# A change to a kernel

A Trainium2 kernel in raw Bass for eight cores. Each change is traced through the code before it is run; then its result is given, and at the end why.

## The inputs

From the reference program:

~~~python
D_MODEL = 1024
BATCH = 2
SEQ = 8192
DEPTH = 1
PLE_DIM = 256
D_MIX = D_MODEL
RET_HEADS = 4
RET_HEAD_DIM = 128
RET_WIDTH = RET_HEADS * RET_HEAD_DIM
RET_CHUNK = 128
MLA_HEADS = 8
MLA_NOPE_DIM = 64
MLA_ROPE_DIM = 32
MLA_QK_DIM = MLA_NOPE_DIM + MLA_ROPE_DIM
MLA_V_DIM = 64
MLA_Q_LORA = 384
MLA_KV_LORA = 256
Q_BLOCK = 128
IN_COLS = 4 * RET_WIDTH + MLA_Q_LORA + MLA_KV_LORA + MLA_ROPE_DIM
D_FF = ((8 * D_MODEL // 3 + 255) // 256) * 256
ROPE_BASE = 10000.0
EPS = 1e-6
def setup_inputs(seed: int = 0) -> dict:
    key = jax.random.key(seed)
    ks = jax.random.split(key, 24)
    L = DEPTH
    def nrm(k, shape, fan_in):
        return jax.random.normal(k, shape, jnp.float32) * (fan_in ** -0.5)
    def gain(k, shape):
        return 1.0 + 0.05 * jax.random.normal(k, shape, jnp.float32)
    return {
        "x": jax.random.normal(ks[0], (BATCH, SEQ, D_MODEL), jnp.float32),
        "p": jax.random.normal(ks[1], (DEPTH, BATCH, SEQ, PLE_DIM), jnp.float32),
        "positions": jnp.broadcast_to(jnp.arange(SEQ, dtype=jnp.int32)[None], (BATCH, SEQ)),
        "pre_mix_norm": gain(ks[2], (L, D_MODEL)),
        "w_in": nrm(ks[3], (L, D_MODEL, IN_COLS), D_MODEL),
        "ret_gn_w": gain(ks[4], (L, RET_WIDTH)),
        "mla_q_norm": gain(ks[5], (L, MLA_Q_LORA)),
        "w_uq": nrm(ks[6], (L, MLA_Q_LORA, MLA_HEADS * MLA_QK_DIM), MLA_Q_LORA),
        "mla_kv_norm": gain(ks[7], (L, MLA_KV_LORA)),
        "w_ukv": nrm(ks[8], (L, MLA_KV_LORA, MLA_HEADS * (MLA_NOPE_DIM + MLA_V_DIM)), MLA_KV_LORA),
        "w_o": nrm(ks[9], (L, D_MIX, D_MODEL), D_MIX),
        "post_mix_norm": gain(ks[10], (L, D_MODEL)),
        "pre_ffn_norm": gain(ks[11], (L, D_MODEL)),
        "w_gate": nrm(ks[12], (L, D_MODEL, D_FF), D_MODEL),
        "w_up": nrm(ks[13], (L, D_MODEL, D_FF), D_MODEL),
        "w_down": nrm(ks[14], (L, D_FF, D_MODEL), D_FF),
        "post_ffn_norm": gain(ks[15], (L, D_MODEL)),
        "w_ple_proj": nrm(ks[16], (L, PLE_DIM, D_MODEL), PLE_DIM),
        "ple_norm": gain(ks[17], (L, D_MODEL)),
        "w_ple_gate": nrm(ks[18], (L, D_MODEL, D_MODEL), D_MODEL),
        "b_ple_gate": 0.02 * jax.random.normal(ks[19], (L, D_MODEL), jnp.float32),
    }
~~~

## The kernel

This version passes the check below. Parts that the changes do not touch are left out, as marked.

~~~python
import contextlib
import math
import numpy as np
import concourse.bass as bass
import concourse.mybir as mybir
from concourse.bass_utils import run_bass_kernel_spmd
F32 = mybir.dt.float32
BF16 = mybir.dt.bfloat16
I32 = mybir.dt.int32
AF = mybir.ActivationFunctionType
ALU = mybir.AluOpType
D = 1024
S = 8192
NBLK = 64
NG = 8
NCH = 16
NOWN = 16
INC = 2720
DFF = 2816
NFC = 22
EPS = 1e-6
PI = math.pi
RET_LOGG = [math.log(1.0 - 2.0 ** (-5.0 - h)) for h in range(4)]
SM_SCALE = 1.0 / math.sqrt(96.0)
ACOLS = 53184
class Arena:
    def __init__(self, tile, ncols):
        self.t = tile
        self.n = ncols
        self.top = 0
    def f32(self, cols):
        off = self.top
        self.top += cols
        assert self.top <= self.n, ("arena overflow", self.top, self.n)
        return self.t[:, off:off + cols]
    def bf(self, cols):
        return self.f32((cols + 1) // 2).bitcast(BF16)[:, 0:cols]
    def i32(self, cols):
        return self.f32(cols).bitcast(I32)
class Chain:
    def __init__(self, e, sem, start=0):
        self.e = e
        self.sem = sem
        self.n = start
    def mark(self, ins):
        ins.then_inc(self.sem, 1)
        self.n += 1
    def settle(self):
        self.e.wait_ge(self.sem, self.n)
def build_program():
    nc = bass.Bass("TRN2", target_bir_lowering=False)
    def din(name, shape, dt=F32):
        return nc.dram_tensor(name, shape, dt, kind="ExternalInput").ap()
    x_all = din("x_all", [S, D])
    x_turned = din("x_turned", [NCH, 128, 8, 512])
    p_own = din("p_own", [NOWN * 128, 256])
    pos_all = din("pos_all", [128, NBLK], I32)
    chunk_end = din("chunk_end", [128, 8])
    before = din("before", [128, 8])
    amask = din("amask", [128, 8 * 256])
    rope_inv = din("rope_inv", [128, 80])
    pre_mix_norm = din("pre_mix_norm", [D])
    w_in = din("w_in", [D, INC])
    ret_gn_w = din("ret_gn_w", [512])
    mla_q_norm = din("mla_q_norm", [384])
    w_uq = din("w_uq", [384, 768])
    mla_kv_norm = din("mla_kv_norm", [256])
    w_ukv = din("w_ukv", [256, 1024])
    w_o = din("w_o", [D, D])
    post_mix_norm = din("post_mix_norm", [D])
    pre_ffn_norm = din("pre_ffn_norm", [D])
    w_gate = din("w_gate", [D, DFF])
    w_up = din("w_up", [D, DFF])
    w_down = din("w_down", [DFF, D])
    post_ffn_norm = din("post_ffn_norm", [D])
    w_ple_proj = din("w_ple_proj", [256, D])
    ple_norm = din("ple_norm", [D])
    w_ple_gate = din("w_ple_gate", [D, D])
    b_ple_gate = din("b_ple_gate", [D])
    out = nc.dram_tensor("out", [NOWN * 128, D], F32, kind="ExternalOutput").ap()
    hs = nc.dram_tensor("hs", [NOWN * 128, D], F32, kind="Internal").ap()
    hnd = nc.dram_tensor("hnd", [NOWN * 128, D], BF16, kind="Internal").ap()
    end = nc.dram_tensor("end", [NOWN * 128, D], F32, kind="Internal").ap()
    es = contextlib.ExitStack()
    def sem(name):
        return es.enter_context(nc.semaphore(name))
    A = Arena(es.enter_context(nc.sbuf_tensor("arena", [128, ACOLS], F32))[:, :], ACOLS)
    PS = es.enter_context(nc.psum_tensor("ps", [128, 4096], F32))[:, :]
    banks = [PS[:, i * 512:(i + 1) * 512] for i in range(8)]
    pairs = [PS[:, i * 1024:(i + 1) * 1024] for i in range(4)]
    cv = Chain(None, sem("v_self"))
    ca = Chain(None, sem("a_self"))
    cg = Chain(None, sem("g_self"))
    ident = A.bf(128)
    identf = A.f32(128)
    cmask = A.bf(128)
    ones_t = A.f32(128)
    epsc = A.f32(1)
    gam = A.f32(512)
    inv_m = A.f32(16)
    stat = A.f32(64)
    junk = A.bf(1024)
    pos_own_f = A.f32(NOWN)
    m_carry = A.top
    ckvnT = A.bf(2 * S)
    cqnT = A.bf(3 * 2048)
    KT_A = A.bf(S)
    retT = A.bf(4 * 2048)
    m_ph12 = A.top
    ck3 = ckvnT.rearrange("p (k t) -> p k t", k=2)
    cq3 = cqnT.rearrange("p (k t) -> p k t", k=3)
    rt3 = retT.rearrange("p (k t) -> p k t", k=4)
    w_in_sb = A.bf(8 * INC)
    w_in3 = w_in_sb.rearrange("p (k n) -> p k n", k=8)
    pmn = A.f32(8)
    XT = [A.bf(4096).rearrange("p (k t) -> p k t", k=8) for _ in range(2)]
    XS = [A.f32(1024) for _ in range(2)]
    KT1 = [A.f32(512) for _ in range(2)]
    KT2 = [A.f32(512) for _ in range(2)]
    QT1 = A.f32(512)
    QT2 = A.f32(512)
    KB = [A.bf(512) for _ in range(4)]
    VE0 = [A.bf(512) for _ in range(2)]
    VE = [None] + [A.bf(512) for _ in range(3)]
    VM = [None] + [A.bf(512) for _ in range(3)]
    qb = A.bf(512)
    qkT = A.bf(1024)
    PT = A.bf(512)
    yn = A.f32(512)
    SGT = [A.f32(512) for _ in range(2)]
    ro = A.bf(512)
    CS = [A.f32(640) for _ in range(2)]
    TA, TB = QT1[:, 0:320], QT2[:, 0:320]
    TC_, TD = A.f32(320), A.f32(320)
    TI = TC_.bitcast(I32)
    pos_i = A.i32(NBLK)
    pos_f = A.f32(NBLK)
    inv80 = A.f32(80)
    che = A.f32(8)
    bef = A.f32(8)
    dk = A.f32(32)
    gg = A.f32(8)
    xss = A.f32(NBLK)
    xv = A.f32(NBLK)
    xr2 = A.f32(NBLK)
    xsd = A.f32(NBLK)
    xr = A.f32(NBLK)
    xep = A.f32(NBLK)
    css = A.f32(NBLK)
    csd = A.f32(NBLK)
    crc = A.f32(NBLK)
    qst = A.f32(3 * NCH)
    dkr = [A.f32(16) for _ in range(2)]
    geps = [A.f32(4) for _ in range(2)]
    gnst = A.f32(48)
    Rst = A.f32(512)
    Tt = A.f32(512)
    Rsel = A.bf(512)
    ckvn = [A.bf(1024) for _ in range(2)]
    krs = [A.f32(128) for _ in range(2)]
    kr1 = A.f32(128)
    kr2 = A.f32(128)
    krst = A.bf(4 * 96)
    cqn = A.bf(384)
    ckv_f32 = ckvnT.bitcast(F32)
    stg0 = [ckv_f32[:, i * INC:(i + 1) * INC] for i in range(3)]
    w_in_src = w_in.rearrange("(k p) n -> p k n", p=128)
    dk4 = dk.rearrange("p (a s h) -> p a s h", a=2, s=4)
    gg3 = gg.rearrange("p (a h) -> p a h", a=2)
    che3 = che.rearrange("p (a s) -> p a s", a=2)
    krst3 = krst.rearrange("p (s d) -> p s d", s=4)
    def trig_args(e, mark, settle, posf, nb, half, inv, T):
        n = nb * half
        Aa, Bb, Cc, Dd = [t[:, 0:n] for t in T]
        Bi = Bb.bitcast(I32)
        a3 = Aa.rearrange("p (b j) -> p b j", b=nb)
        mark(e.tensor_tensor(out=a3, in0=posf.unsqueeze(2).to_broadcast([128, nb, half]),
                             in1=inv.unsqueeze(1).to_broadcast([128, nb, half]), op=ALU.mult))
        settle()
        mark(e.tensor_scalar(out=Bi, in0=Aa, scalar1=1.0 / (2 * PI), scalar2=None, op0=ALU.mult))
        settle()
        mark(e.tensor_copy(out=Cc, in_=Bi))
        settle()
        mark(e.scalar_tensor_tensor(out=Aa, in0=Cc, scalar=-2 * PI, in1=Aa, op0=ALU.mult, op1=ALU.add))
        settle()
        mark(e.tensor_scalar(out=Bb, in0=Aa, scalar1=PI, scalar2=-2 * PI, op0=ALU.is_gt, op1=ALU.mult))
        mark(e.tensor_scalar(out=Dd, in0=Aa, scalar1=PI / 2, scalar2=None, op0=ALU.add))
        settle()
        mark(e.tensor_tensor(out=Cc, in0=Aa, in1=Bb, op=ALU.add))
        settle()
        mark(e.tensor_scalar(out=Cc, in0=Cc, scalar1=-PI, scalar2=PI, op0=ALU.max, op1=ALU.min))
        mark(e.tensor_scalar(out=Bb, in0=Dd, scalar1=PI, scalar2=-2 * PI, op0=ALU.is_gt, op1=ALU.mult))
        settle()
        mark(e.tensor_tensor(out=Dd, in0=Dd, in1=Bb, op=ALU.add))
        settle()
        return e.tensor_scalar(out=Dd, in0=Dd, scalar1=-PI, scalar2=PI, op0=ALU.max, op1=ALU.min)
    def trig(e, nb, half, T, Cf, Sf):
        n = nb * half
        C3 = Cf.rearrange("p (b j) -> p b j", b=nb)
        S3 = Sf.rearrange("p (b j) -> p b j", b=nb)
        c3 = T[3][:, 0:n].rearrange("p (b j) -> p b j", b=nb)
        s3 = T[2][:, 0:n].rearrange("p (b j) -> p b j", b=nb)
        e.activation(out=C3[:, :, 0:half], in_=c3, func=AF.Sin)
        e.activation(out=C3[:, :, half:2 * half], in_=c3, func=AF.Sin)
        e.activation(out=S3[:, :, 0:half], in_=s3, func=AF.Sin, scale=-1.0)
        return e.activation(out=S3[:, :, half:2 * half], in_=s3, func=AF.Sin)
    NB = NBLK
    d_misc, d_pos = sem("d_misc"), sem("d_pos")
    d_w0 = [sem("d_w0_%d" % i) for i in range(3)]
    d_xT = [sem("d_xT%d" % i) for i in range(2)]
    d_x = [sem("d_x%d" % i) for i in range(2)]
    g_const, a_const, v_const, a_w, v_w, v_pos = sem("g_const"), sem("a_const"), sem("v_const"), sem("a_w"), sem("v_w"), sem("v_pos")
    g_trig, a_trig, a_sx, v_st, a_sd, v_xr = sem("g_trig"), sem("a_trig"), sem("a_sx"), sem("v_st"), sem("a_sd"), sem("v_xr")
    p_rk, p_rv, p_ck, p_rq, p_rg, p_cq = sem("p_rk"), sem("p_rv"), sem("p_ck"), sem("p_rq"), sem("p_rg"), sem("p_cq")
    v_rk, v_ve, v_vm, v_ck, v_rq, v_cqn, v_pt = (sem("v_rk"), sem("v_ve"), sem("v_vm"), sem("v_ck"), sem("v_rq"),
                                                 sem("v_cqn"), sem("v_pt"))
    a_rc, a_rcq, a_sg, a_tc, a_tk, a_qk, a_gn, a_cq, a_ro = (sem("a_rc"), sem("a_rcq"), sem("a_sg"), sem("a_tc"), sem("a_tk"),
                                                             sem("a_qk"), sem("a_gn"), sem("a_cq"), sem("a_ro"))
    g_kb, g_qb, g_kr, g_T, g_ro, v_R = sem("g_kb"), sem("g_qb"), sem("g_kr"), sem("g_T"), sem("g_ro"), sem("v_R")
    p_u, p_tc, p_tk, p_y, p_tq, p_s, p_tcq, p_tro = (sem("p_u"), sem("p_tc"), sem("p_tk"), sem("p_y"), sem("p_tq"), sem("p_s"),
                                                     sem("p_tcq"), sem("p_tro"))
    v_gn, v_yn = sem("v_gn"), sem("v_yn")
    def ve_of(n):
        return VE0[(n // 4) % 2] if n % 4 == 0 else VE[n % 4]
    def sp_stage1(e):
        e.dma_start(out=inv80, in_=rope_inv).then_inc(d_misc, 16)
        e.dma_start(out=inv_m, in_=rope_inv[:, 64:80]).then_inc(d_misc, 16)
        e.dma_start(out=pmn, in_=pre_mix_norm.rearrange("(k p) -> p k", p=128), allow_slow_non_contiguous=True).then_inc(d_misc, 16)
        e.dma_start(out=che, in_=chunk_end).then_inc(d_misc, 16)
        e.dma_start(out=bef, in_=before).then_inc(d_misc, 16)
        e.dma_start(out=pos_i, in_=pos_all).then_inc(d_pos, 16)
        for k in range(8):
            if k >= 3:
                j = k - 3
                e.wait_ge(a_w if j % 2 == 0 else v_w, j // 2 + 1)
            e.dma_start(out=stg0[k % 3], in_=w_in_src[:, k, :]).then_inc(d_w0[k % 3], 16)
            if k < 2:
                e.dma_start(out=XS[k], in_=x_all[k * 128:(k + 1) * 128, :]).then_inc(d_x[k], 16)
        for n in range(2, NB):
            e.wait_ge(a_sx, n - 1)
            e.dma_start(out=XS[n % 2], in_=x_all[n * 128:(n + 1) * 128, :]).then_inc(d_x[n % 2], 16)
    def pe_stage1(e):
        e.wait_ge(g_const, 1)
        def proj(n, c0, ncols, bank):
            xt = XT[(n // 4) % 2]
            t = slice((n % 4) * 128, (n % 4 + 1) * 128)
            for kc in range(8):
                ins = e.matmul(bank[:, 0:ncols], lhsT=xt[:, kc, t], rhs=w_in3[:, kc, c0:c0 + ncols], start=(kc == 0), stop=(kc == 7))
            return ins
        def project(n):
            c, s = n // 4, n % 4
            if s == 0:
                e.wait_ge(d_xT[c % 2], 16 * (c // 2 + 1))
            if s == 0:
# ... lines 255 to 324 left out
        def retained(c):
            e.wait_ge(a_tk, c + 1)
            e.wait_ge(v_pt, c + 1)
            e.wait_ge(v_R, c + 1)
            for h in range(4):
                hs_ = slice(h * 128, (h + 1) * 128)
                e.matmul(banks[7][:, hs_], lhsT=PT[:, hs_], rhs=VE0[c % 2][:, hs_], start=True, stop=False)
                ins = e.matmul(banks[7][:, hs_], lhsT=qkT[:, hs_], rhs=Rsel[:, hs_], start=False, stop=True)
            ins.then_inc(p_y, 1)
        def turn_qk(c):
            t6 = banks[6].bitcast(BF16)
            if c >= 1:
                e.wait_ge(a_tc, c)
            e.wait_ge(g_qb, c + 1)
            e.wait_ge(g_kb, 4 * c + 1)
            for h in range(4):
                e.transpose(out=t6[:, h * 128:(h + 1) * 128], in_=qb[:, h * 128:(h + 1) * 128], identity=ident)
            for h in range(4):
                ins = e.transpose(out=t6[:, 512 + h * 128:512 + (h + 1) * 128], in_=KB[0][:, h * 128:(h + 1) * 128], identity=ident)
            ins.then_inc(p_tq, 1)
        def inner(c):
            e.wait_ge(v_ck, 4 * c + 2)
            e.wait_ge(a_qk, c + 1)
            for h in range(4):
                hs_ = slice(h * 128, (h + 1) * 128)
                ins = e.matmul(banks[0][:, hs_], lhsT=qkT[:, 512 + h * 128:512 + (h + 1) * 128], rhs=qkT[:, hs_], start=True, stop=True)
            ins.then_inc(p_s, 1)
        def turn_cq(c):
            t6 = banks[6].bitcast(BF16)
            e.wait_ge(a_qk, c + 1)
            e.wait_ge(v_cqn, c + 1)
            for k in range(3):
                ins = e.transpose(out=t6[:, k * 128:(k + 1) * 128], in_=cqn[:, k * 128:(k + 1) * 128], identity=ident)
            ins.then_inc(p_tcq, 1)
        def turn_out(c):
            t6 = banks[6].bitcast(BF16)
            e.wait_ge(a_cq, min(c + 2, NCH))
            e.wait_ge(g_ro, c + 1)
            for h in range(4):
                ins = e.transpose(out=t6[:, h * 128:(h + 1) * 128], in_=ro[:, h * 128:(h + 1) * 128], identity=ident)
            ins.then_inc(p_tro, 1)
# ... lines 366 to 383 left out
        update(NB - 1)
        turn_latent(NCH - 1)
        retained(NCH - 1)
        e.wait_ge(a_tc, NCH)
        turn_out(NCH - 1)
    def act_stage1(e):
        ca.e = e
# ... lines 391 to 396 left out
        def squares(n):
            e.wait_ge(d_x[n % 2], 16 * (n // 2 + 1))
            e.activation(out=XS[n % 2], in_=XS[n % 2], func=AF.Square, accum_out=xss[:, n:n + 1]).then_inc(a_sx, 1)
        def tables(c):
            t = CS[c % 2]
            e.wait_ge(g_trig, c + 1)
            if c >= 2:
                e.wait_ge(v_rk, 4 * c - 4)
                e.wait_ge(v_rq, c - 1)
                e.wait_ge(g_kr, c - 1)
            e.activation(out=t[:, 0:320], in_=TD, func=AF.Sin, scale=-2 * PI)
            e.activation(out=t[:, 320:640], in_=TC_, func=AF.Sin, scale=-2 * PI).then_inc(a_trig, 1)
        def deviation(c):
            e.wait_ge(v_st, c + 1)
            e.activation(out=xsd[:, 4 * c:4 * c + 4], in_=xv[:, 4 * c:4 * c + 4], func=AF.Sqrt).then_inc(a_sd, 1)
# ... lines 412 to 420 left out
        for n in range(NB):
# ... lines 422 to 428 left out
            ca.mark(e.activation(out=junk[:, 0:256], in_=bank[:, 0:256], func=AF.Square, accum_out=css[:, n:n + 1]))
            ca.settle()
            e.activation(out=csd[:, n:n + 1], in_=css[:, n:n + 1], func=AF.Sqrt, bias=xep[:, n:n + 1], scale=1.0 / 256).then_inc(a_rc, 1)
            if s == 0:
                e.wait_ge(p_cq, c + 1)
                ca.mark(e.activation(out=junk[:, 0:384], in_=banks[1][:, 0:384], func=AF.Square, accum_out=qst[:, 3 * c:3 * c + 1]))
                ca.settle()
                e.activation(out=qst[:, 3 * c + 1:3 * c + 2], in_=qst[:, 3 * c:3 * c + 1], func=AF.Sqrt, bias=xep[:, n:n + 1], scale=1.0 / 384).then_inc(a_rcq, 1)
                e.wait_ge(v_xr, c + 1)
                if c >= 2:
                    e.wait_ge(g_ro, c - 1)
                e.activation(out=SGT[c % 2], in_=banks[0], func=AF.Silu, scale=xr[:, n:n + 1]).then_inc(a_sg, 1)
                if c + 1 < NCH:
                    tables(c + 1)
                if c >= 1:
                    e.wait_ge(p_tc, c)
                    e.copy(out=ck3[:, :, (c - 1) * 512:c * 512], in_=banks[6].bitcast(BF16).rearrange("p (k t) -> p k t", k=2)).then_inc(a_tc, 1)
                    e.wait_ge(p_tk, c)
                    e.copy(out=KT_A[64:96, (c - 1) * 512:c * 512], in_=banks[7].bitcast(BF16)[64:96, 0:512]).then_inc(a_tk, 1)
            if n + 6 < NB:
                squares(n + 6)
            if s == 1:
                e.wait_ge(p_tq, c + 1)
                e.copy(out=qkT, in_=banks[6].bitcast(BF16)).then_inc(a_qk, 1)
            if s == 2:
                if c + 1 < NCH:
                    deviation(c + 1)
                e.wait_ge(p_tcq, c + 1)
                e.copy(out=cq3[:, :, c * 128:(c + 1) * 128], in_=banks[6].bitcast(BF16)[:, 0:384].rearrange("p (k t) -> p k t", k=3)).then_inc(a_cq, 1)
            if s == 3 and c >= 1:
                e.wait_ge(p_tro, c)
                e.copy(out=rt3[:, :, (c - 1) * 128:c * 128], in_=banks[6].bitcast(BF16)[:, 0:512].rearrange("p (k t) -> p k t", k=4)).then_inc(a_ro, 1)
        c = NCH
        e.wait_ge(p_tc, c)
        e.copy(out=ck3[:, :, (c - 1) * 512:c * 512], in_=banks[6].bitcast(BF16).rearrange("p (k t) -> p k t", k=2)).then_inc(a_tc, 1)
        e.wait_ge(p_tk, c)
        e.copy(out=KT_A[64:96, (c - 1) * 512:c * 512], in_=banks[7].bitcast(BF16)[64:96, 0:512]).then_inc(a_tk, 1)
        e.wait_ge(v_gn, c)
        e.activation(out=gnst[:, 36:40], in_=gnst[:, 32:36], func=AF.Sqrt).then_inc(a_gn, 1)
        e.wait_ge(p_tro, c)
        e.copy(out=rt3[:, :, (c - 1) * 128:c * 128], in_=banks[6].bitcast(BF16)[:, 0:512].rearrange("p (k t) -> p k t", k=4)).then_inc(a_ro, 1)
    def dve_stage1(e):
        cv.e = e
        e.wait_ge(d_pos, 16)
        e.wait_ge(d_misc, 80)
        cv.mark(e.tensor_copy(out=pos_f, in_=pos_i))
        cv.mark(e.tensor_scalar(out=inv80, in0=inv80, scalar1=1.0 / (2 * PI), scalar2=None, op0=ALU.mult))
        cv.settle()
        e.tensor_copy(out=pos_own_f, in_=pos_f.rearrange("p (c s) -> p c s", s=4)[:, :, 0]).then_inc(v_pos, 1)
        e.wait_ge(a_const, 1)
        e.tensor_scalar(out=dk, in0=dk, scalar1=128.0 ** -0.5, scalar2=None, op0=ALU.mult)
        e.tensor_scalar(out=gg, in0=gg, scalar1=EPS, scalar2=None, op0=ALU.mult).then_inc(v_const, 1)
        def row_stats(c):
            q = slice(4 * c, 4 * c + 4)
            a = c % 2
            e.wait_ge(a_sx, 4 * c + 4)
            e.wait_ge(v_const, 1)
            if c >= 2:
                e.wait_ge(v_ve, 4 * c - 4)
                e.wait_ge(v_gn, c - 1)
            cv.mark(e.tensor_scalar(out=xv[:, q], in0=xss[:, q], scalar1=1.0 / 1024, scalar2=EPS, op0=ALU.mult, op1=ALU.add))
            cv.settle()
            cv.mark(e.reciprocal(out=xr2[:, q], in_=xv[:, q]))
            cv.mark(e.tensor_scalar(out=xep[:, q], in0=xv[:, q], scalar1=EPS, scalar2=None, op0=ALU.mult))
            cv.mark(e.tensor_scalar(out=geps[a], in0=gg3[:, a, :], scalar1=xv[:, 4 * c:4 * c + 1], scalar2=None, op0=ALU.mult))
            cv.settle()
            e.tensor_tensor(out=dkr[a].rearrange("p (s h) -> p s h", s=4), in0=dk4[:, a, :, :], in1=xr2[:, q].unsqueeze(2).to_broadcast([128, 4, 4]),
                            op=ALU.mult).then_inc(v_st, 1)
        def row_scale(c):
            q = slice(4 * c, 4 * c + 4)
            e.wait_ge(a_sd, c + 1)
            e.reciprocal(out=xr[:, q], in_=xsd[:, q]).then_inc(v_xr, 1)
        def rope_products(src, t, s, T1, T2):
            s4 = src.rearrange("p (h a d) -> p h a d", h=4, a=2)
            b4 = T2.rearrange("p (h a d) -> p h a d", h=4, a=2)
            C = t[:, s * 80:s * 80 + 64]
            Sn = t[:, 320 + s * 80:320 + s * 80 + 64]
            e.tensor_tensor(out=T1.rearrange("p (h d) -> p h d", h=8), in0=src.rearrange("p (h d) -> p h d", h=8),
                            in1=C.unsqueeze(1).to_broadcast([128, 8, 64]), op=ALU.mult)
            e.scalar_tensor_tensor(out=b4[:, :, 0, :], in0=s4[:, :, 1, :], scalar=-1.0, in1=Sn.unsqueeze(1).to_broadcast([128, 4, 64]), op0=ALU.mult, op1=ALU.mult)
            return e.tensor_tensor(out=b4[:, :, 1, :], in0=s4[:, :, 0, :], in1=Sn.unsqueeze(1).to_broadcast([128, 4, 64]), op=ALU.mult)
        def group_stats(c):
            e.wait_ge(p_y, c + 1)
            if c >= 1:
                e.wait_ge(v_yn, c)
            cv.settle()
            for h in range(4):
                cv.mark(e.bn_stats(out=gnst[:, h * 6:(h + 1) * 6], in_=banks[7][:, h * 128:(h + 1) * 128]))
            cv.settle()
            for h in range(4):
                cv.mark(e.bn_aggr(out=gnst[:, 24 + 2 * h:26 + 2 * h], in_=gnst[:, h * 6:(h + 1) * 6]))
            cv.settle()
            e.tensor_tensor(out=gnst[:, 32:36], in0=gnst[:, 24:32].rearrange("p (h t) -> p h t", h=4)[:, :, 1], in1=geps[c % 2], op=ALU.add).then_inc(v_gn, 1)
        def group_norm(c):
            e.wait_ge(a_gn, c + 1)
            cv.mark(e.reciprocal(out=gnst[:, 40:44], in_=gnst[:, 36:40]))
            if c >= 1:
                e.wait_ge(g_ro, c)
            cv.settle()
            for h in range(4):
                ins = e.tensor_scalar(out=yn[:, h * 128:(h + 1) * 128], in0=banks[7][:, h * 128:(h + 1) * 128],
                                      scalar1=gnst[:, 24 + 2 * h:25 + 2 * h], scalar2=gnst[:, 40 + h:41 + h], op0=ALU.subtract, op1=ALU.mult)
            ins.then_inc(v_yn, 1)
        def carry_on(c):
            e.wait_ge(p_u, 4 * c + 4)
            e.wait_ge(g_T, c + 1)
            if c >= 1:
                e.wait_ge(p_y, c)
            e.tensor_tensor(out=Rsel, in0=Tt, in1=banks[5], op=ALU.add)
            e.tensor_tensor(out=Rst, in0=Tt, in1=banks[4], op=ALU.add).then_inc(v_R, 1)
        for k in range(1, 8, 2):
            e.wait_ge(d_w0[k % 3], 16 * (k // 3 + 1))
            e.tensor_scalar(out=w_in3[:, k, :], in0=stg0[k % 3], scalar1=pmn[:, k:k + 1], scalar2=None, op0=ALU.mult).then_inc(v_w, 1)
        row_stats(0)
        row_scale(0)
        for n in range(NB):
            c, s = n // 4, n % 4
            t = CS[c % 2]
            rk, rv, ck = [banks[((0, 6, 9, 13)[s] + i) % 4] for i in range(3)]
            e.wait_ge(a_trig, c + 1)
            e.wait_ge(p_rk, n + 1)
            if n >= 2:
                e.wait_ge(g_kb, n - 1)
            rope_products(rk, t, s, KT1[n % 2], KT2[n % 2]).then_inc(v_rk, 1)
            if s == 2 and c >= 1:
                group_norm(c - 1)
            e.wait_ge(p_rv, n + 1)
            e.wait_ge(v_st, c + 1)
            if n >= 4:
                e.wait_ge(p_u, n - 3)
            if s == 0 and c >= 2:
                e.wait_ge(p_y, c - 1)
            e.tensor_tensor(out=ve_of(n).rearrange("p (h d) -> p h d", h=4), in0=rv.rearrange("p (h d) -> p h d", h=4),
                            in1=dkr[c % 2][:, s * 4:s * 4 + 4].unsqueeze(2).to_broadcast([128, 4, 128]), op=ALU.mult).then_inc(v_ve, 1)
            e.wait_ge(a_rc, n + 1)
            cv.mark(e.reciprocal(out=crc[:, n:n + 1], in_=csd[:, n:n + 1]))
            if s >= 1:
                e.wait_ge(v_ve, n + 1)
                e.tensor_scalar(out=VM[s], in0=VE[s], scalar1=bef[:, (c % 2) * 4 + s:(c % 2) * 4 + s + 1], scalar2=None, op0=ALU.mult).then_inc(v_vm, 1)
            if s == 0 and c >= 2:
                e.wait_ge(p_tc, c - 1)
                e.wait_ge(g_kr, c - 1)
            cv.settle()
            e.wait_ge(v_xr, c + 1)
            e.tensor_scalar(out=ckvn[c % 2][:, s * 256:(s + 1) * 256], in0=ck[:, 0:256], scalar1=crc[:, n:n + 1], scalar2=None, op0=ALU.mult)
            e.tensor_scalar(out=krs[c % 2][:, s * 32:(s + 1) * 32], in0=ck[:, 256:288], scalar1=xr[:, n:n + 1], scalar2=None, op0=ALU.mult).then_inc(v_ck, 1)
            if s == 0:
                e.wait_ge(p_rq, c + 1)
                if c >= 1:
                    e.wait_ge(g_qb, c)
                rope_products(banks[3], t, 0, QT1, QT2).then_inc(v_rq, 1)
                e.wait_ge(a_rcq, c + 1)
                cv.mark(e.reciprocal(out=qst[:, 3 * c + 2:3 * c + 3], in_=qst[:, 3 * c + 1:3 * c + 2]))
                if c >= 1:
                    e.wait_ge(p_tcq, c)
                cv.settle()
                e.tensor_scalar(out=cqn, in0=banks[1][:, 0:384], scalar1=qst[:, 3 * c + 2:3 * c + 3], scalar2=None, op0=ALU.mult).then_inc(v_cqn, 1)
                if c >= 1:
                    carry_on(c - 1)
            if s == 1 and c >= 1:
                group_stats(c - 1)
            if s == 2:
                if c + 1 < NCH:
                    row_stats(c + 1)
                e.wait_ge(p_s, c + 1)
                if c >= 1:
                    e.wait_ge(p_y, c)
                e.tensor_tensor(out=PT.rearrange("p (h c) -> p h c", h=4), in0=banks[0].rearrange("p (h c) -> p h c", h=4),
                                in1=cmask.unsqueeze(1).to_broadcast([128, 4, 128]), op=ALU.mult).then_inc(v_pt, 1)
            if s == 3 and c + 1 < NCH:
                row_scale(c + 1)
        carry_on(NCH - 1)
        group_stats(NCH - 1)
        group_norm(NCH - 1)
    def pool_stage1(e):
        cg.e = e
        for c in range(2):
            e.dma_start(out=XT[c], in_=x_turned[c]).then_inc(d_xT[c], 16)
        cg.mark(e.memset(ones_t, 1.0))
        cg.mark(e.memset(epsc, EPS))
        for h in range(4):
            cg.mark(e.memset(gam[:, h * 128:(h + 1) * 128], math.exp(512 * RET_LOGG[h])))
        cg.mark(e.memset(krst, 0.0))
        cg.mark(e.memset(Rst, 0.0))
        cg.settle()
        cg.mark(e.affine_select(out=identf, in_=ones_t, pattern=[[-1, 128]], compare_op=ALU.is_equal, fill=0.0, base=0, channel_multiplier=1))
        cg.mark(e.affine_select(out=cmask, in_=ones_t, pattern=[[1, 128]], compare_op=ALU.is_ge, fill=0.0, base=0, channel_multiplier=-1))
        cg.settle()
        e.tensor_copy(out=ident, in_=identf).then_inc(g_const, 1)
        e.wait_ge(v_pos, 1)
        e.memset(TA, 0.0).then_inc(g_const, 1)
        e.wait_ge(g_const, 2)
        def turns(c):
            if c >= 1:
                e.wait_ge(a_trig, c)
                e.wait_ge(g_qb, c)
            cg.settle()
            cg.mark(e.tensor_tensor(out=TA.rearrange("p (b j) -> p b j", b=4), in0=pos_f[:, 4 * c:4 * c + 4].unsqueeze(2).to_broadcast([128, 4, 80]),
                                    in1=inv80.unsqueeze(1).to_broadcast([128, 4, 80]), op=ALU.mult))
            cg.settle()
            cg.mark(e.tensor_copy(out=TI, in_=TA))
            cg.settle()
            cg.mark(e.tensor_copy(out=TB, in_=TI))
            cg.settle()
            cg.mark(e.tensor_tensor(out=TA, in0=TA, in1=TB, op=ALU.subtract))
            cg.settle()
            cg.mark(e.tensor_scalar(out=TB, in0=TA, scalar1=0.25, scalar2=None, op0=ALU.add))
            cg.mark(e.tensor_scalar(out=TC_, in0=TA, scalar1=0.5, scalar2=None, op0=ALU.is_gt))
            cg.settle()
            cg.mark(e.tensor_scalar(out=TD, in0=TB, scalar1=0.5, scalar2=None, op0=ALU.is_gt))
            cg.mark(e.tensor_tensor(out=TC_, in0=TC_, in1=TA, op=ALU.subtract))
            cg.settle()
            e.tensor_tensor(out=TD, in0=TD, in1=TB, op=ALU.subtract).then_inc(g_trig, 1)
        def rope_key(c):
            t = CS[c % 2]
            k4 = krs[c % 2].rearrange("p (s a d) -> p s a d", s=4, a=2)
            a4 = kr1.rearrange("p (s a d) -> p s a d", s=4, a=2)
            b4 = kr2.rearrange("p (s a d) -> p s a d", s=4, a=2)
            C = t[:, 0:320].rearrange("p (s d) -> p s d", s=4)[:, :, 64:80]
            Sn = t[:, 320:640].rearrange("p (s d) -> p s d", s=4)[:, :, 64:80]
            e.wait_ge(v_ck, 4 * c + 4)
            if c >= 1:
                e.wait_ge(g_kr, c)
            for a in range(2):
                cg.mark(e.tensor_tensor(out=a4[:, :, a, :], in0=k4[:, :, a, :], in1=C, op=ALU.mult))
                cg.mark(e.tensor_tensor(out=b4[:, :, a, :], in0=k4[:, :, 1 - a, :], in1=Sn, op=ALU.mult))
            if c >= 1:
                e.wait_ge(p_tk, c)
            cg.settle()
            e.tensor_tensor(out=krst3[:, :, 64:80], in0=a4[:, :, 0, :], in1=b4[:, :, 0, :], op=ALU.subtract)
            e.tensor_tensor(out=krst3[:, :, 80:96], in0=a4[:, :, 1, :], in1=b4[:, :, 1, :], op=ALU.add).then_inc(g_kr, 1)
        def gated(c):
            e.wait_ge(v_yn, c + 1)
            e.wait_ge(a_sg, c + 1)
            if c >= 1:
                e.wait_ge(p_tro, c)
            e.tensor_tensor(out=ro, in0=yn, in1=SGT[c % 2], op=ALU.mult).then_inc(g_ro, 1)
        turns(0)
        for n in range(NB):
            c, s = n // 4, n % 4
            if s == 0 and c >= 1:
                rope_key(c - 1)
            e.wait_ge(v_rk, n + 1)
            if n >= 4:
                e.wait_ge(p_u, n - 3)
            if s == 0 and c >= 1:
                e.wait_ge(p_tq, c)
            e.tensor_tensor(out=KB[s], in0=KT1[n % 2], in1=KT2[n % 2], op=ALU.add).then_inc(g_kb, 1)
            if s == 0:
                if c >= 1 and c + 1 < NCH:
                    e.wait_ge(p_ck, 4 * c)
                    e.dma_start(out=XT[(c + 1) % 2], in_=x_turned[c + 1]).then_inc(d_xT[(c + 1) % 2], 16)
                e.wait_ge(v_rq, c + 1)
                if c >= 1:
                    e.wait_ge(p_tq, c)
                e.tensor_tensor(out=qb, in0=QT1, in1=QT2, op=ALU.add).then_inc(g_qb, 1)
            if s == 1:
                if c >= 1:
                    e.wait_ge(v_R, c)
                e.tensor_tensor(out=Tt, in0=Rst, in1=gam, op=ALU.mult).then_inc(g_T, 1)
                if c + 1 < NCH:
                    turns(c + 1)
            if s == 2 and c >= 1:
                gated(c - 1)
        rope_key(NCH - 1)
        gated(NCH - 1)
    with nc.Block() as stage1:
        stage1.sync(sp_stage1)
        stage1.tensor(pe_stage1)
        stage1.scalar(act_stage1)
        stage1.vector(dve_stage1)
        stage1.gpsimd(pool_stage1)
    A.top = m_ph12
    mlaT = A.bf(4 * 2048)
    mla3 = mlaT.rearrange("p (k t) -> p k t", k=4)
    w_o_sb = A.bf(8 * 1024)
    w_o3 = w_o_sb.rearrange("p (k n) -> p k n", k=8)
    m_E = A.top
    w_ukv_sb = A.bf(2 * 1024)
    w_ukv3 = w_ukv_sb.rearrange("p (k n) -> p k n", k=2)
    wkv4 = w_ukv_sb.rearrange("p (k h t d) -> p k h t d", k=2, h=8, t=2)
    w_uq_sb = A.bf(3 * 768)
    w_uq3 = w_uq_sb.rearrange("p (k n) -> p k n", k=3)
    wq4 = w_uq_sb.rearrange("p (k h d) -> p k h d", k=3, h=8)
    w_rot = A.bf(3 * 768)
    w_rot3 = w_rot.rearrange("p (k n) -> p k n", k=3)
    wr4 = w_rot.rearrange("p (k h d) -> p k h d", k=3, h=8)
    cosT = A.f32(2048)
    sinT = A.f32(2048)
    u12 = A.f32(1024)
    u1, u2 = u12[:, 0:512], u12[:, 512:1024]
    T4q = [u12[:, i * 256:(i + 1) * 256] for i in range(4)]
    m_E6 = A.top
    KT_B = A.bf(S)
    Vp = A.bf(NBLK * 2 * 66)
    Vp4 = Vp.rearrange("p (b a d) -> p b a d", b=NBLK, a=2)
    kvn = A.f32(2)
    qn = A.f32(3)
    gnw = A.f32(4)
    QT = A.bf(2 * 2048)
    QT3 = QT.rearrange("p (a t) -> p a t", a=2)
    am = A.bf(8 * 256)
    am3 = am.rearrange("p (i q) -> p i q", i=8)
    PTS = [A.bf(1024) for _ in range(3)]
    onrm = A.bf(256)
    o_sb = A.f32(256)
    rden = A.f32(256)
    Cq = A.f32(NOWN * 32)
    Sq = A.f32(NOWN * 32)
    padc = A.f32(96)
    pads = A.f32(96)
    E4 = m_E
    assert m_E6 - m_E == 6 * 1408
    wg3 = A.t[:, m_carry:m_carry + 11264].bitcast(BF16).rearrange("p (k n) -> p k n", k=8)
    wu3 = A.t[:, E4:E4 + 11264].bitcast(BF16).rearrange("p (k n) -> p k n", k=8)
    w_o_src = w_o.rearrange("(k p) n -> p k n", p=128)
    wg_src = w_gate.rearrange("(k p) n -> p k n", p=128)
    wu_src = w_up.rearrange("(k p) n -> p k n", p=128)
    d_wo, d_wg, d_wu, g_wo = sem("d_wo"), sem("d_wg"), sem("d_wu"), sem("g_wo")
    d_aw, d_an = sem("d_aw"), sem("d_an")
    g_rot, g_vp, g_pad = sem("g_rot"), sem("g_vp"), sem("g_pad")
    v_am, v_kv, v_uq, v_rot, v_kb = sem("v_am"), sem("v_kv"), sem("v_uq"), sem("v_rot"), sem("v_kb")
    v_tq, a_tq, v_padd, p_pad, v_cs = sem("v_tq"), sem("a_tq"), sem("v_padd"), sem("p_pad"), sem("v_cs")
    p_kv, a_ev, v_ev = sem("p_kv"), sem("a_ev"), sem("v_ev")
    p_q, a_q, v_q = sem("p_q"), sem("a_q"), sem("v_q")
    p_sc, a_exp, p_pv, p_acc, a_o, v_rd, p_bc, v_on = (sem("p_sc"), sem("a_exp"), sem("p_pv"), sem("p_acc"), sem("a_o"),
                                                       sem("v_rd"), sem("p_bc"), sem("v_on"))
    KTS = [KT_A, KT_B]
    NKV = 48
    steps = []
    for g in range(NG):
        for a in range(2):
            for kp in range(2 * (g + 1)):
                steps.append((g, a, kp))
    NST = len(steps)
    def last(t):
        g, a, kp = steps[t]
        return kp == 2 * (g + 1) - 1
    def sp_stage2(e):
        e.dma_start(out=kvn, in_=mla_kv_norm.rearrange("(k p) -> p k", p=128), allow_slow_non_contiguous=True).then_inc(d_an, 16)
        e.dma_start(out=gnw, in_=ret_gn_w.rearrange("(k p) -> p k", p=128), allow_slow_non_contiguous=True).then_inc(d_an, 16)
        e.dma_start(out=qn, in_=mla_q_norm.rearrange("(k p) -> p k", p=128), allow_slow_non_contiguous=True).then_inc(d_an, 16)
    def pool_stage2(e):
        e.dma_start(out=w_ukv3, in_=w_ukv.rearrange("(k p) n -> p k n", p=128)).then_inc(d_aw, 16)
        e.dma_start(out=w_uq3, in_=w_uq.rearrange("(k p) n -> p k n", p=128)).then_inc(d_aw, 16)
        e.dma_start(out=am, in_=amask).then_inc(d_aw, 16)
        e.memset(w_rot, 0.0).then_inc(g_rot, 1)
        e.memset(padc, 0.0)
        e.memset(pads, 0.0).then_inc(g_pad, 1)
        e.memset(Vp4[:, :, :, 64:65], 1.0).then_inc(g_vp, 1)
        for k in range(0, 8, 4):
            e.dma_start(out=w_o3[:, k:k + 4, :], in_=w_o_src[:, k:k + 4, :]).then_inc(d_wo, 16)
        e.wait_ge(d_wo, 32)
        e.wait_ge(d_an, 48)
        for k in range(4):
            ins = e.tensor_scalar(out=w_o3[:, k, :], in0=w_o3[:, k, :], scalar1=gnw[:, k:k + 1], scalar2=None, op0=ALU.mult)
        ins.then_inc(g_wo, 1)
        e.wait_ge(p_q, 32)
        for k in range(8):
            e.dma_start(out=wg3[:, k, :], in_=wg_src[:, k, :]).then_inc(d_wg, 16)
        e.wait_ge(v_q, 32)
        for k in range(6):
            e.dma_start(out=wu3[:, k, :], in_=wu_src[:, k, :]).then_inc(d_wu, 16)
    def pe_stage2(e):
        for ib in range(NOWN):
            e.wait_ge(v_padd, ib + 1)
            if ib >= 6:
                e.wait_ge(v_cs, ib - 5)
            e.transpose(out=banks[ib % 6][0:96, 0:128], in_=padc, identity=identf)
            e.transpose(out=banks[ib % 6][0:96, 128:256], in_=pads, identity=identf).then_inc(p_pad, 1)
        e.wait_ge(v_kv, 1)
        e.wait_ge(v_rot, 1)
        e.wait_ge(v_am, 1)
        e.wait_ge(g_vp, 1)
        e.wait_ge(v_cs, NOWN)
        def keys_values(hp):
            for u in range(NKV):
                w = hp * NKV + u
                if u >= 6:
                    e.wait_ge(a_ev if w % 2 == 0 else v_ev, (w - 6) // 2 + 1)
                ps = banks[u % 6]
                if u < 32:
                    h, tt = 2 * hp + u // 16, u % 16
                    for kc in range(2):
                        ins = e.matmul(ps[0:64, :], lhsT=w_ukv3[:, kc, h * 128:h * 128 + 64], rhs=ck3[:, kc, tt * 512:(tt + 1) * 512], start=(kc == 0), stop=(kc == 1))
                else:
                    for j in range(4):
                        blk = (u - 32) * 4 + j
                        for kc in range(2):
                            ins = e.matmul(ps[:, j * 128:(j + 1) * 128], lhsT=ck3[:, kc, blk * 128:(blk + 1) * 128], rhs=wkv4[:, kc, 2 * hp:2 * hp + 2, 1, :], start=(kc == 0), stop=(kc == 1))
                ins.then_inc(p_kv, 1)
            e.wait_ge(a_ev, (hp + 1) * NKV // 2)
            e.wait_ge(v_ev, (hp + 1) * NKV // 2)
        def queries(hp):
            for w in range(8):
                h, tt = 2 * hp + w // 4, w % 4
                if w >= 3:
                    e.wait_ge(v_q, hp * 8 + w - 2)
                    e.wait_ge(a_q, hp * 8 + w - 2)
                for ps, wt in ((banks[2 * (w % 3)], w_uq3), (banks[2 * (w % 3) + 1], w_rot3)):
                    for kc in range(3):
                        ins = e.matmul(ps[0:96, :], lhsT=wt[:, kc, h * 96:(h + 1) * 96], rhs=cq3[:, kc, tt * 512:(tt + 1) * 512], start=(kc == 0), stop=(kc == 2))
                ins.then_inc(p_q, 1)
            e.wait_ge(v_q, (hp + 1) * 8)
            e.wait_ge(a_q, (hp + 1) * 8)
        def scores(hp, t):
            g, a, kp = steps[t]
            ps = pairs[t % 3]
            for j in range(4):
                blk = 4 * kp + j
                ins = e.matmul(ps[:, j * 256:(j + 1) * 256], lhsT=KTS[a][0:96, blk * 128:(blk + 1) * 128], rhs=QT3[0:96, a, g * 256:(g + 1) * 256],
                               start=True, stop=(blk < 8 * g))
                if blk >= 8 * g:
                    ins = e.matmul(ps[:, j * 256:(j + 1) * 256], lhsT=ident, rhs=am3[:, blk - 8 * g, :], start=False, stop=True)
            ins.then_inc(p_sc, 1)
        def denominators(r):
            e.wait_ge(v_rd, r + 1)
            e.matmul(banks[6 + r % 2][0:64, 256:512], lhsT=ones_t[64:65, 0:64], rhs=rden[64:65, :], start=True, stop=True).then_inc(p_bc, 1)
        def values(hp, t):
            g, a, kp = steps[t]
            r = 16 * hp + 2 * g + a
            acc = banks[6 + r % 2]
            if kp == 0 and r >= 2:
                e.wait_ge(v_on, r - 1)
            e.wait_ge(a_exp, hp * NST + t + 1)
            for j in range(4):
                blk = 4 * kp + j
                ins = e.matmul(acc[0:65, 0:256], lhsT=Vp4[:, blk, a, 0:65], rhs=PTS[t % 3][:, j * 256:(j + 1) * 256], start=(blk == 0), stop=(blk == 8 * g + 7))
            ins.then_inc(p_pv, 1)
            return r
# ... lines 859 to 978 left out
    def at_f32(off, cols):
        assert off + cols <= ACOLS, ("arena overflow", off + cols)
        return A.t[:, off:off + cols]
    def at_bf(off, cols):
        return at_f32(off, (cols + 1) // 2).bitcast(BF16)[:, 0:cols]
    KA = m_carry + 11264
    RT = KA + 4096
    XW = E4 + 11264
    wd3 = at_bf(RT, NFC * 1024).rearrange("p (k n) -> p k n", k=NFC)
    bc_post = at_f32(KA, 1024)
    HX = [at_f32(KA + 1024, 1024), at_f32(KA + 2048, 1024), at_f32(XW, 1024)]
    TM = [at_f32(XW + 1024, 1024), at_f32(XW + 2048, 1024)]
    HN = [at_bf(XW + 3072 + i * 512, 1024) for i in range(2)]
    HT = [at_bf(XW + 4096 + i * 512, 1024) for i in range(2)]
    pfn = at_f32(XW + 5120, 8)
    d_m3 = sem("d_m3")
    d_x3 = [sem("d_x3_%d" % i) for i in range(3)]
# ... lines 996 to 999 left out
    def own(ib):
        return slice(ib * 128, (ib + 1) * 128)
    def st_m(i):
        return stat[:, (i % 4) * 4:(i % 4) * 4 + 4]
    def st_h(i):
        return stat[:, 16 + (i % 4) * 4:20 + (i % 4) * 4]
    def sp_stage3(e):
        e.dma_start(out=bc_post, in_=post_mix_norm.partition_broadcast(128)).then_inc(d_m3, 16)
        e.dma_start(out=pfn, in_=pre_ffn_norm.rearrange("(k p) -> p k", p=128), allow_slow_non_contiguous=True).then_inc(d_m3, 16)
        def rows(i):
            if i >= 3:
                e.wait_ge(d_hs[i % 3], 16 * (i // 3))
                e.wait_ge(v_hn, i - 2)
            e.dma_start(out=HX[i % 3], in_=x_all[i * 512:i * 512 + 128, :]).then_inc(d_x3[i % 3], 16)
        def turned(i):
            e.wait_ge(v_hT, i + 1)
            e.dma_start(out=hnd[own(i), :], in_=HT[i % 2]).then_inc(d_hn[i % 2], 16)
# ... lines 1017 to 1034 left out
        def turn(i):
            e.wait_ge(v_hn, i + 1)
            if i >= 2:
                e.wait_ge(v_hT, i - 1)
            tb = banks[4 + i % 2].bitcast(BF16)
            for kc in range(8):
                ins = e.transpose(out=tb[:, kc * 128:(kc + 1) * 128], in_=HN[i % 2][:, kc * 128:(kc + 1) * 128], identity=ident)
            ins.then_inc(p_hT, 1)
# ... lines 1043 to 1056 left out
        def stat_h(j):
            e.wait_ge(g_h, j + 1)
            ca.settle()
            ca.mark(e.activation(out=junk, in_=HX[j % 3], func=AF.Square, accum_out=st_h(j)[:, 0:1]))
            ca.settle()
            e.activation(out=st_h(j)[:, 2:3], in_=st_h(j)[:, 0:1], func=AF.Sqrt, bias=epsc, scale=1.0 / 1024).then_inc(a_rh, 1)
# ... lines 1063 to 1071 left out
    def dve_stage3(e):
        cv.e = e
        e.wait_ge(d_m3, 32)
        def norm_h(j):
            e.wait_ge(a_rh, j + 1)
            cv.mark(e.reciprocal(out=st_h(j)[:, 3:4], in_=st_h(j)[:, 2:3]))
            if j >= 2:
                e.wait_ge(p_hT, j - 1)
            cv.settle()
            e.tensor_scalar(out=HN[j % 2], in0=HX[j % 3], scalar1=st_h(j)[:, 3:4], scalar2=None, op0=ALU.mult).then_inc(v_hn, 1)
        def turned(j):
            e.wait_ge(p_hT, j + 1)
            if j >= 2:
                e.wait_ge(d_hn[j % 2], 16 * (j // 2))
            e.tensor_tensor(out=HT[j % 2].rearrange("p (k t) -> p k t", k=8), in0=banks[4 + j % 2].bitcast(BF16).rearrange("p (k t) -> p k t", k=8),
                            in1=pfn.unsqueeze(2).to_broadcast([128, 8, 128]), op=ALU.mult).then_inc(v_hT, 1)
        for i in range(NOWN):
            e.wait_ge(a_rm, i + 1)
# ... lines 1090 to 1101 left out
    def pool_stage3(e):
        for k in range(6, 8):
            e.dma_start(out=wu3[:, k, :], in_=wu_src[:, k, :]).then_inc(d_wu, 16)
        for i in range(NOWN):
            e.wait_ge(d_x3[i % 3], 16 * (i // 3 + 1))
            e.wait_ge(v_mx, i + 1)
            e.tensor_tensor(out=HX[i % 3], in0=HX[i % 3], in1=TM[i % 2], op=ALU.add).then_inc(g_h, 1)
# ... lines 1109 to 1115 left out
    HR = [at_f32(KA + 1024, 1024), at_f32(KA + 2048, 1024)]
# ... lines 1117 to 1120 left out
    SGM = [at_f32(XW + 7680, 512), at_f32(XW + 8192, 512)]
# ... lines 1122 to 1127 left out
    NEAR = 9
# ... lines 1129 to 1131 left out
    GG = [at_f32(XW + 7680, 1024), bc_pf]
    HB = [at_bf(XW + i * 512, 1024) for i in range(2)]
# ... lines 1134 to 1145 left out
    def st_d(n):
        return stat[:, 32 + (n % 4) * 4:36 + (n % 4) * 4]
    def st_e(n):
        return stat[:, 48 + (n % 4) * 4:52 + (n % 4) * 4]
# ... lines 1150 to 1153 left out
        def rows(n):
            if n >= 2:
                e.wait_ge(d_h2[n % 2], 16 * (n // 2))
            e.dma_start(out=HR[n % 2], in_=hs[own(n), :]).then_inc(d_hr[n % 2], 16)
        def last_rows(n, sem_):
            e.dma_start(out=H2B[n], in_=hs[own(n), :]).then_inc(sem_, 16)
            e.dma_start(out=EN[n], in_=end[own(n), :]).then_inc(sem_, 16)
# ... lines 1161 to 1234 left out
        def turn(i):
            e.wait_ge(a_hb, i + 1)
            if i < 2:
                e.wait_ge(v_dn, NOWN - 1)
            else:
                e.wait_ge(v_h2T, i - 1)
            tb = banks[4 + i % 2].bitcast(BF16)
            for kc in range(8):
                ins = e.transpose(out=tb[:, kc * 128:(kc + 1) * 128], in_=HB[i % 2][:, kc * 128:(kc + 1) * 128], identity=ident)
            ins.then_inc(p_h2T, 1)
# ... lines 1245 to 1282 left out
        def narrow(i):
            if i < NEAR:
                e.wait_ge(d_near[i // 3], 96)
            else:
                e.wait_ge(d_far[i - NEAR], 32)
            if i >= 2:
                e.wait_ge(p_h2T, i - 1)
            e.copy(out=HB[i % 2], in_=H2B[i]).then_inc(a_hb, 1)
# ... lines 1291 to 1330 left out
        def turned(i):
            e.wait_ge(p_h2T, i + 1)
            if i >= 2:
                e.wait_ge(p_gt, i - 1)
            e.tensor_copy(out=H2T[i % 2].rearrange("p k t -> p (k t)"), in_=banks[4 + i % 2].bitcast(BF16)).then_inc(v_h2T, 1)
# ... lines 1336 to 1375 left out
_NC_CACHE = {}
def _rope_inv():
    inv_r = (1.0 / (np.float32(10000.0) ** (np.arange(64, dtype=np.float32) / np.float32(64)))).astype(np.float32)
    inv_m = (1.0 / (np.float32(10000.0) ** (np.arange(16, dtype=np.float32) / np.float32(16)))).astype(np.float32)
    return np.ascontiguousarray(np.broadcast_to(np.concatenate([inv_r, inv_m])[None, :], (128, 80))).astype(np.float32)
def _own_blocks(j):
    blks = []
    for g in range(NG):
        blks.append(8 * g + j)
        blks.append(8 * g + 7 - j)
    return blks
def _key_blocks(j):
    order = []
    for t, own in enumerate(_own_blocks(j)):
        order += [own] + [b for b in range(4 * t, 4 * t + 4) if b != own]
    return order
def core_rows(c):
    return c // 4, _own_blocks(c % 4)
def kernel(**inputs):
# ... lines 1395 to 1399 left out
    W = {n: np.ascontiguousarray(np.asarray(inputs[n], dtype=np.float32)[0]) for n in wnames}
# ... lines 1401 to 1405 left out
    for c in range(8):
# ... lines 1407 to 1412 left out
        m = {
            "x_all": xp.reshape(S, D),
            "x_turned": np.ascontiguousarray(xp.reshape(NCH, 512, 8, 128).transpose(0, 3, 2, 1)),
            "p_own": np.ascontiguousarray(p[b][rows]),
            "pos_all": np.ascontiguousarray(positions[b].reshape(NBLK, 128)[keys].T),
# ... lines 1418 to 1447 left out
~~~

## The check

Each version is built for the chip and then run in the instruction-level simulator with its race detector on. The run must end, and the outputs must be finite and agree with the reference within bounds. A version can fail by a data race, a semaphore race, a deadlock, NaN or inf, wrong values, a read of memory that it has not written, or a refusal by the build. The simulator fills memory that was never written with NaN and refuses most reads of bytes that still belong to an earlier tile.

## Change 1, to the kernel above

~~~diff
--- before.py
+++ after.py
@@ -101,6 +101,7 @@
     stat = A.f32(64)
     junk = A.bf(1024)
     pos_own_f = A.f32(NOWN)
+    pfn = A.f32(8)
     m_carry = A.top
     ckvnT = A.bf(2 * S)
     cqnT = A.bf(3 * 2048)
@@ -621,7 +622,8 @@
         def turns(c):
             if c >= 1:
                 e.wait_ge(a_trig, c)
-                e.wait_ge(g_qb, c)
+            if c >= 2:
+                e.wait_ge(g_qb, c - 1)
             cg.settle()
             cg.mark(e.tensor_tensor(out=TA.rearrange("p (b j) -> p b j", b=4), in0=pos_f[:, 4 * c:4 * c + 4].unsqueeze(2).to_broadcast([128, 4, 80]),
                                     in1=inv80.unsqueeze(1).to_broadcast([128, 4, 80]), op=ALU.mult))
@@ -664,6 +666,7 @@
                 e.wait_ge(p_tro, c)
             e.tensor_tensor(out=ro, in0=yn, in1=SGT[c % 2], op=ALU.mult).then_inc(g_ro, 1)
         turns(0)
+        turns(1)
         for n in range(NB):
             c, s = n // 4, n % 4
             if s == 0 and c >= 1:
@@ -686,8 +689,8 @@
                 if c >= 1:
                     e.wait_ge(v_R, c)
                 e.tensor_tensor(out=Tt, in0=Rst, in1=gam, op=ALU.mult).then_inc(g_T, 1)
-                if c + 1 < NCH:
-                    turns(c + 1)
+                if c + 2 < NCH:
+                    turns(c + 2)
             if s == 2 and c >= 1:
                 gated(c - 1)
         rope_key(NCH - 1)
~~~

### Trace

**Step 1. Hunks.**
- Hunk 1: adds `pfn = A.f32(8)` before `m_carry`. Every later arena offset moves up by 8 fp32 columns.
- Hunk 2: in `turns(c)`, the wait `g_qb >= c` (for c >= 1) becomes `g_qb >= c - 1` (for c >= 2). `a_trig >= c` stays. Buffers: TA, TB, TC_, TD.
- Hunk 3: adds `turns(1)` directly after `turns(0)`.
- Hunk 4: at s == 1 of chunk c, `turns(c + 2)` replaces `turns(c + 1)`.

**Step 2. Does the arena still fit?** In columns, m_carry = 64+128+64+128+1+512+16+64+512+16+8 = 1513. The four persistent buffers add 8192+3072+4096+4096 = 19456, giving m_ph12 = 20969. The stage 1 allocations from `w_in_sb` to `cqn` add 32088, giving 53057 columns, or 212,228 bytes against 53184 columns, or 212,736 bytes. Stage 2: 20969 + 8192 gives m_E = 29161; 8448 more gives m_E6, and 14793 more ends at 52402. Both fit. In stage 3, `wd3` ends at 16873 + 11264 = 28137, below E4 = 29161. Some later `at_f32` offsets are left out.

**Step 3. Is the new name harmful?** `pfn = at_f32(XW + 5120, 8)` rebinds the name later in the same function. Stage 3 closures run after that rebinding and use its bytes, which `sp_stage3` loads. The early `pfn` is merely unused space.

**Step 4. Call sequence and count of g_trig.** The calls are turns(0), turns(1), then turns(2) at n = 1, turns(3) at n = 5, and so on to turns(15) at n = 53 (c = 13). That is sixteen increments in order, and `tables(c)` still waits for `g_trig >= c + 1`.

**Step 5. TC_ and TD: can turns overwrite what ACT still reads?** turns(2) waits `a_trig >= 2`, so tables(1) has finished reading both. turns(1) waits `a_trig >= 1` likewise. The retained wait covers these two buffers.

**Step 6. Can the earlier wait lock up?** turns(1) needs tables(0). Pool's next post, KB[0], already needs `v_rk >= 1`, and DVE produces that only after `a_trig >= 1`, so no dependence is added there. For c = 7, turns(9) at n = 29 needs `a_trig >= 9`, from tables(8) in ACT's block n = 28. That call needs g_trig 9 from turns(8) (n = 25) and `g_kr >= 7` from rope_key(6) at Pool n = 28. Both precede turns(9). No cycle shows in the printed lines; parts of ACT and PE are left out.

**Step 7. TA and TB, middle trip.** `TA, TB = QT1[:, 0:320], QT2[:, 0:320]`, so these are query scratch too. turns(9), at Pool n = 29, waits `g_qb >= 8`: QT1 and QT2 of chunk 7 have been read. Could DVE write QT1 for chunk 8 meanwhile? At n = 32 DVE first waits `g_kb >= 31`, the increment of KB for n = 30, which Pool issues after turns(9). Its completion needs every Q7 core to finish its share, and each core takes instructions in order, so turns(9) is finished. The last call, turns(15) at n = 53, is followed by DVE n = 56, which waits `g_kb >= 55`, posted at n = 54. The steady state is ordered by `e.wait_ge(g_kb, n - 1)`.

**Step 8. TA and TB, first trip.** turns(1) waits only `a_trig >= 1`, since the new condition starts at c >= 2. It then writes TA and TB several times and reads them back. What holds DVE's `rope_products(banks[3], t, 0, QT1, QT2)` at n = 0 behind it? DVE waits there on `a_trig >= 1`, `p_rk >= 1`, `p_rv >= 1`, `v_st >= 1`, `a_rc >= 1`, `v_xr >= 1` and `p_rq >= 1`. Both `if n >= 2` (g_kb) and `if c >= 1` (g_qb) are skipped.

turns(1) posts g_trig 2. Its consumer, tables(1), comes after ACT's a_rc, a_rcq and a_sg for n = 0, so it cannot be behind that a_rc. KB[0]'s g_kb 1 needs v_rk 1. `turn_qk(0)` waits for g_qb 1, which itself needs v_rq 1 from this product, so it cannot precede it. The left-out project lines are not fully visible, but the first query projection uses banks[3], which has no earlier printed Pool consumer.

Opposite order: does turns(1) wait for DVE's product or for qb(0)? It formerly waited `g_qb >= 1`; that is gone. Pool and DVE may therefore write and read QT1[:, 0:320] and QT2[:, 0:320] together. Engines synchronize only through semaphores, as the Trainium skill's architecture overview states.

**Step 9. Weighing.** The unordered pair exists once, at startup: turns(1) on Pool against the chunk 0 query products on DVE. Even if turns(1) happens to finish during DVE's wait for the projection, nothing orders it. If values collide, query or angle errors would follow, but the race detector should meet the overlap itself first. The forecast is a data race in stage 1 on QT1/QT2.

Verdict before the run: it fails with a data race (chance of passing: 7 in 100).

### Result

The version failed with a data race.

~~~text
RaceCondition: Single-core race (core 0)
WRITE(arena) without proper synchronization with prior op WRITE(arena) which is Pool instruction #31, but this WRITE is only synchronized with Pool instructions through #27.
Prior Instruction I-6834 :  PL TensorTensor out=[dt.float32@arena_set+40049:[[53184, 128], [1, 320]]] in=[dt.float32@arena_set+40049:[[53184, 128], [1, 320]], dt.float32@arena_set+40561:[[53184, 128], [1, 320]]] op=AluOpType.subtract  update:S[g_self]++1
Current Instruction I-4822 : DVE TensorTensor out=[dt.float32@arena_set+40049:[[53184, 128], [1, 512]]] in=[dt.float32@ps_set+1536:[[4096, 128], [1, 512]], dt.float32@arena_set+46961:[[53184, 128], [0, 8], [1, 64]]] op=AluOpType.mult 
~~~

## Trying a fix

Step 8 found it: Pool #31 is the subtract into TA (40049, QT1) in `turns(1)`; DVE's chunk 0 query product knows Pool only through #27, the end of `turns(0)`. DVE must wait for `turns(1)`: a Pool `g_qb` wait there would deadlock, and separate scratch overflows the arena.

~~~diff
--- before.py
+++ after.py
@@ -578,4 +578,5 @@
                 if c >= 1:
                     e.wait_ge(g_qb, c)
+                e.wait_ge(g_trig, min(c + 2, NCH))
                 rope_products(banks[3], t, 0, QT1, QT2).then_inc(v_rq, 1)
                 e.wait_ge(a_rcq, c + 1)
~~~

The last instruction of `turns(c + 1)` posts the awaited count, so its scratch accesses precede the product; `turns(c + 2)` still waits for `g_qb >= c + 1`. At startup `turns(1)` needs only `a_trig >= 1`; later its counterpart precedes a `g_kb` post that DVE already awaits, so no cycle is visible. The cap serves chunk 15. The main remaining risk is a hidden dependence in left-out ACT or PE lines. Chance of passing: 90 in 100.

The patched version passed the check.

The passing run confirms the added wait and shows no lock-up; the patched version was not run on a chip. It cures the fault. It gives up the overlap of `turns(1)` with the chunk 0 query product; later chunks were already ordered through `g_kb`. "DVE must wait" is too strong: `turns(1)` could instead follow the chunk 0 `g_qb` post. "No cycle is visible" rested partly on left-out ACT and PE lines.

## Why change 1 failed

The deciding rule is in the Trainium skill's architecture overview: engines run in parallel and synchronize only through semaphores. Before the change, `turns(1)` waited for `g_qb` >= 1, after the chunk 0 products had been written and read. After it, `turns(1)` waits only for `a_trig` >= 1, and DVE waits for nothing that follows `turns(1)` on Pool before it writes the chunk 0 query products into the same columns of QT1 and QT2. A chip could therefore corrupt the angles or queries; whether it does depends on timing, and no chip run is shown.

The trace in hindsight. The forecast was right, and step 8 decided it. Recounting the arena puts QT2 at 40561, as the message prints; step 2's totals 53057 and 52402 hold.

Steps 2, 6 and 8 leaned partly on left-out lines: later stage offsets, parts of ACT and PE, and the projection. The patched version keeps the hoisted calls and the added `pfn`, so its passing the check shows no lock-up and no space fault there. Step 7's steady state is not tested by that run: the added wait stands at every chunk, so `g_trig` as well as `g_kb` orders the later trips. The printed waits bear step 7 out.

To carry over. When a producer is called earlier or its wait is relaxed, find every buffer aliased to its scratch and look for an ordering against each other user on every trip. Check the first trip separately, since waits under conditions such as `if n >= 2` and `if c >= 1` are skipped there.
